# A change to a kernel

A Trainium2 kernel in Tile. Each change is traced through the code before it is run; then its result is given, and at the end why.

## The inputs

From the reference program:

~~~python
D_MODEL = 1024
BATCH = 1
SEQ = 512
DEPTH = 1
DEC_BATCH = 8
DEC_SEQ = 4
PAST_LEN = 4096
PAGE_SIZE = 128
N_META = 16
D_MIX = D_MODEL
D_MLSTM = D_MIX // 2
D_LRU = D_MIX - D_MLSTM
MLSTM_HEADS = 4
MLSTM_HEAD_DIM = D_MLSTM // MLSTM_HEADS
LRU_BLOCKS = 8
LRU_BLOCK_DIM = D_LRU // LRU_BLOCKS
CONV_WIDTH = 4
LRU_C = 8.0
CHUNK = 64
D_FF = ((8 * D_MODEL // 3 + 127) // 128) * 128
EPS = 1e-6
SPLITS = [D_MLSTM, 2 * D_MLSTM, 3 * D_MLSTM, 4 * D_MLSTM, 4 * D_MLSTM + MLSTM_HEADS,
          4 * D_MLSTM + 2 * MLSTM_HEADS, 4 * D_MLSTM + 2 * MLSTM_HEADS + D_LRU]
D_IN = 4 * D_MLSTM + 2 * MLSTM_HEADS + 2 * D_LRU
kernel_name = "hymba_mlstm_rglru_macaron_step"
~~~

The reference program's inputs, by name, type and shape:

~~~text
x_prompt: float32 [1, 512, 1024]
x_sample: float32 [8, 4, 1024]
state_mlstm_C: float32 [1, 8, 4, 128, 128]
state_mlstm_n: float32 [1, 8, 4, 128]
state_mlstm_m: float32 [1, 8, 4]
state_lru_h: float32 [1, 8, 512]
state_conv: float32 [1, 8, 3, 512]
meta_tokens: float32 [16, 1024]
g_ff1: float32 [1, 1024]
w_ff1_gate: float32 [1, 1024, 2816]
w_ff1_up: float32 [1, 1024, 2816]
w_ff1_down: float32 [1, 2816, 1024]
g_mix: float32 [1, 1024]
w_in: float32 [1, 1024, 3080]
b_gates: float32 [1, 8]
conv_w: float32 [1, 4, 512]
conv_b: float32 [1, 512]
w_rg_a: float32 [1, 8, 64, 64]
b_rg_a: float32 [1, 512]
w_rg_x: float32 [1, 8, 64, 64]
b_rg_x: float32 [1, 512]
lru_lambda: float32 [1, 512]
g_mlstm_out: float32 [1, 512]
g_lru_out: float32 [1, 512]
w_out: float32 [1, 1024, 1024]
g_ff2: float32 [1, 1024]
w_ff2_gate: float32 [1, 1024, 2816]
w_ff2_up: float32 [1, 1024, 2816]
w_ff2_down: float32 [1, 2816, 1024]
g_final: float32 [1024]
~~~

## The kernel

This version passes the check below. Parts that the changes do not touch are left out, as marked.

~~~python
from contextlib import ExitStack
import concourse.bass as bass
import concourse.tile as tile
from concourse import mybir
from concourse._compat import with_exitstack
F32 = mybir.dt.float32
F32R = mybir.dt.float32r
AF = mybir.ActivationFunctionType
ALU = mybir.AluOpType
PSUM = bass.MemoryType.PSUM
P = 128
KD = 8
KF = 22
T = 560
C16 = 16
TQ = T - C16
NP = 528
NB = 8
H = 4
EPS = 1e-6
NEG = -1e30
G1, GM, G2, GF = 0, 8, 16, 24
CW = 32
CB = 48
BA = 52
BX = 56
LAM = 60
GH = 64
GL = 68
CS = 72
H0 = 168
N0 = 200
NCONST = 232
WO = (0, 512, 912, 1184, 1328, 1344)
WTOT = 1376
T0 = (16, 128, 256, 384, 512)
KROWS = (128, 128, 128, 128, 16, 32)
O_HP, O_HS, O_CP, O_CS, O_NP, O_NS = 0, 4, 36, 48, 144, 148
NOUT = 180
@with_exitstack
def hymba_step(ctx, tc, xT, wgu1, wdn1, win, wout, wgu2, wdn2, consts, small, c0t, wrg,
# ... lines 42 to 44 left out
    cst = ctx.enter_context(tc.tile_pool(name="cst", bufs=1))
    xsp = ctx.enter_context(tc.tile_pool(name="xsp", bufs=1))
    wp = ctx.enter_context(tc.tile_pool(name="wp", bufs=3))
    tp = ctx.enter_context(tc.tile_pool(name="tp", bufs=5))
    psm = ctx.enter_context(tc.tile_pool(name="psm", bufs=3, space=PSUM))
    psa = ctx.enter_context(tc.tile_pool(name="psa", bufs=2, space=PSUM))
    chunks = []
    def ff_chunks(wgu, wdn):
        for f in range(KF):
            chunks.append((wgu[f, 0], 1024))
            chunks.append((wgu[f, 1], 1024))
        for d in range(KD):
            for c, n in ((0, 1024), (1024, 1024), (2048, 768)):
                chunks.append((wdn[d, :, c:c + n], n))
# ... lines 59 to 66 left out
    AHEAD = 2
    def w_tiles(i):
        raw = wp.tile([P, 1024], F32, tag="raw", name="raw")
        hi = wp.tile([P, 1024], F32R, tag="hi", name="whi")
        lo = wp.tile([P, 1024], F32R, tag="lo", name="wlo")
        ready[i] = (hi, lo)
        return raw, hi, lo
    def w_part(i, t, c, n):
        raw, hi, lo = t
        nc.sync.dma_start(raw[:, c:c + n], chunks[i][0][:, c:c + n])
        act.copy(hi[:, c:c + n], raw[:, c:c + n])
        dve.tensor_tensor(lo[:, c:c + n], raw[:, c:c + n], hi[:, c:c + n], op=ALU.subtract)
    def prep_to(i):
        while state["emit"] <= min(i, len(chunks) - 1):
            j = state["emit"]
            w_part(j, w_tiles(j), 0, chunks[j][1])
            state["emit"] += 1
    def next_w():
        i = state["use"]
        state["use"] += 1
        prep_to(i + AHEAD)
        return ready.pop(i)
    def split_mm(ps, w, ks, xh, xl, c0, first, last, hfs=(0, 1), wk=None):
        wh, wl = w
        n = (T - c0) // 2
        for j, k in enumerate(ks):
            kk = k if wk is None else wk[j]
            ws = slice(kk * P, (kk + 1) * P)
            for i, (a, b) in enumerate(((wh, xh), (wh, xl), (wl, xh))):
                for hf in hfs:
                    pe.matmul(ps[:, hf, :n], a[:, ws], b[k][:, c0 + hf * n:c0 + hf * n + n],
                              start=first and j == 0 and i == 0,
                              stop=last and j == len(ks) - 1 and i == 2)
    def mm_tile(name="ps"):
        return psm.tile([P, 2, 512], F32, tag="mm", name=name)
    def aux_tile(name="aux"):
        return psa.tile([P, 512], F32, tag="aux", name=name)
    def halves(ap, n):
        return ap.rearrange("p (a b) -> p a b", a=2, b=n)
    X = cst.tile([P, KD, T], F32, name="X")
    C = cst.tile([P, NCONST], F32, name="C")
    sm = cst.tile([H, 10], F32, name="sm")
    eps_c = cst.tile([P, 1], F32, name="eps_c")
    pool.memset(eps_c, EPS)
    one_m = {}
    for n in (1024, 512, 128, 1):
        one_m[n] = cst.tile([P, P], F32, name=f"ones{n}")
        pool.memset(one_m[n], 1.0 / n)
    osm = cst.tile([P, NOUT], F32, name="osm")
    om = cst.tile([H, 9], F32, name="om")
    dum = cst.tile([P, 1], F32, name="dum")
    def new_xs():
        hi = [xsp.tile([P, T], F32R, tag=f"xh{k}", name=f"xh{k}") for k in range(KD)]
        lo = [xsp.tile([P, T], F32R, tag=f"xl{k}", name=f"xl{k}") for k in range(KD)]
        return hi, lo
    def newton(r, v, t, c=0.0):
        dve.scalar_tensor_tensor(t, v, c, r, op0=ALU.add, op1=ALU.mult)
        dve.scalar_tensor_tensor(t, t, -0.5, r, op0=ALU.mult, op1=ALU.mult)
        dve.scalar_tensor_tensor(r, t, 1.5, r, op0=ALU.add, op1=ALU.mult)
    def rsqrt(r, v, t):
        act.activation(r, v, AF.Abs_reciprocal_sqrt, bias=eps_c)
        newton(r, v, t, EPS)
    def tmp(name="tmp"):
        return tp.tile([P, T], F32, tag="t", name=name)
    class Norm:
        def __init__(self, gcol, c0):
            self.g, self.c0 = gcol, c0
            self.acc = cst.tile([P, T], F32, tag="acc", name="acc")
            self.r = cst.tile([P, T], F32, tag="r", name="r")
            self.hi, self.lo = new_xs()
        def split(self, d):
            c0 = self.c0
            x = X[:, d, c0:]
            g = C[:, self.g + d:self.g + d + 1]
            act.activation(self.hi[d][:, c0:], x, AF.Identity, scale=g)
            dve.scalar_tensor_tensor(self.lo[d][:, c0:], x, g, self.hi[d][:, c0:].bitcast(F32),
                                     op0=ALU.mult, op1=ALU.subtract)
        def square(self, d):
            c0 = self.c0
            x = X[:, d, c0:]
            if d == 0:
                act.activation(self.acc[:, c0:], x, AF.Square)
            else:
                s = tmp("sq")
                act.activation(s[:, c0:], x, AF.Square)
                pool.tensor_tensor(self.acc[:, c0:], self.acc[:, c0:], s[:, c0:], op=ALU.add)
        def add(self, d):
            self.split(d)
            self.square(d)
        def finish(self):
            c0 = self.c0
            n = (T - c0) // 2
            t = tmp("rn")
            for hf in range(2):
                o = slice(c0 + hf * n, c0 + hf * n + n)
                ps = aux_tile("psn")
                pe.matmul(ps[:, :n], one_m[1024], self.acc[:, o], start=True, stop=True)
                rsqrt(self.r[:, o], ps[:, :n], t[:, o])
            return self.r
    def ffn_up(nrm, c0, hh, hl, f, pg, pu, r):
        n = (T - c0) // 2
        t, u = tmp("t"), tmp("u")
        tv, uv, rv = t[:, c0:], u[:, c0:], r[:, c0:]
        dve.tensor_tensor(halves(tv, n), pg[:, :, :n], halves(rv, n), op=ALU.mult)
        act.activation(tv, tv, AF.Silu)
        dve.tensor_tensor(halves(uv, n), pu[:, :, :n], halves(rv, n), op=ALU.mult)
        dve.tensor_tensor(uv, uv, tv, op=ALU.mult)
        act.copy(hh[f][:, c0:], uv)
        dve.tensor_tensor(hl[f][:, c0:], uv, hh[f][:, c0:], op=ALU.subtract)
    CK = [(0, 8), (8, 16), (16, 22)]
    def down_mm(ps, w3, hh, hl, c0, hfs=(0, 1), ck=CK):
        for c, (a, b) in enumerate(ck):
            w = next_w() if w3 is None else w3[c]
            split_mm(ps, w, range(a, b), hh, hl, c0, a == 0, b == KF, hfs, range(b - a))
    def h_tiles(hp):
        return ([hp.tile([P, T], F32R, name=f"hh{f}") for f in range(KF)],
                [hp.tile([P, T], F32R, name=f"hl{f}") for f in range(KF)])
    def resid(ps, d, c0, hfs=(0, 1)):
        n = (T - c0) // 2
        xv = halves(X[:, d, c0:], n)[:, hfs[0]:hfs[-1] + 1]
        dve.scalar_tensor_tensor(xv, ps[:, hfs[0]:hfs[-1] + 1, :n], 0.5, xv, op0=ALU.mult, op1=ALU.add)
    n1 = Norm(G1, 0)
    nc.sync.dma_start(X[:, 0, :], xT[0])
    nc.scalar.dma_start(C, consts)
    wt = [w_tiles(i) for i in range(3)]
    state["emit"] = 3
    with tc.tile_pool(name="hp1", bufs=1) as hp:
        hh, hl = h_tiles(hp)
        p3 = [mm_tile("pg"), mm_tile("pu"), mm_tile("pg")]
        have_x, have_w, done = -1, [0, 0, 0], [0, 0, 0]
        for kind, j in (("w", 0), ("x", 0), ("x", 1), ("w", 1), ("x", 2), ("w", 2), ("x", 3), ("w", 0), ("x", 4),
                        ("w", 1), ("x", 5), ("w", 2), ("x", 6), ("x", 7)):
            if kind == "w":
                w_part(j, wt[j], have_w[j] * P, 512)
                have_w[j] += 4
            else:
                if j:
                    nc.sync.dma_start(X[:, j, :], xT[j])
                n1.split(j)
                have_x = j
            for i in range(3):
                ks = range(done[i], min(have_x + 1, have_w[i]))
                if ks:
                    split_mm(p3[i], ready[i], ks, n1.hi, n1.lo, 0, ks[0] == 0, ks[-1] == KD - 1)
                    done[i] = ks[-1] + 1
        nc.scalar.dma_start(sm, small)
        for i in range(3):
            next_w()
        for d in range(KD):
            n1.square(d)
        r = None
        for f in range(KF):
            pg, pu = (p3[0], p3[1]) if f == 0 else (p3[2] if f == 1 else mm_tile("pg"), mm_tile("pu"))
            if f > 1:
                split_mm(pg, next_w(), range(KD), n1.hi, n1.lo, 0, True, True)
            if f > 0:
                split_mm(pu, next_w(), range(KD), n1.hi, n1.lo, 0, True, True)
            else:
                r = n1.finish()
            ffn_up(n1, 0, hh, hl, f, pg, pu, r)
        nm = Norm(GM, 0)
        for d in range(KD):
            ps = mm_tile("pd")
            down_mm(ps, None, hh, hl, 0)
            resid(ps, d, 0)
            nm.add(d)
    n2 = Norm(G2, C16)
    mixer(tc, dict(locals()))
    with tc.tile_pool(name="hp2", bufs=1) as hp:
        hh, hl = h_tiles(hp)
        r = None
        for f in range(KF):
            pg, pu = mm_tile("pg"), mm_tile("pu")
            split_mm(pg, next_w(), range(KD), n2.hi, n2.lo, C16, True, True)
            if r is None:
                r = n2.finish()
            split_mm(pu, next_w(), range(KD), n2.hi, n2.lo, C16, True, True)
            ffn_up(n2, C16, hh, hl, f, pg, pu, r)
        act.activation(dum, eps_c, AF.Abs_reciprocal_sqrt)
        acc = cst.tile([P, T], F32, tag="acc", name="acc")
        rf = cst.tile([P, T], F32, tag="r", name="rf")
        g = [C[:, GF + d:GF + d + 1] for d in range(KD)]
        def out_square(d, hf):
            x, o = X[:, d, C16 + 272 * hf:C16 + 272 * hf + 272], slice(272 * hf, 272 * hf + 272)
            if d == 0:
                act.activation(acc[:, o], x, AF.Square)
            else:
                s = tmp("sq")
                act.activation(s[:, :272], x, AF.Square)
                if d == KD - 1:
                    act.activation(x, x, AF.Identity, scale=g[d])
                    return s
                pool.tensor_tensor(acc[:, o], acc[:, o], s[:, :272], op=ALU.add)
            act.activation(x, x, AF.Identity, scale=g[d])
        for d in range(KD - 2):
            ps = mm_tile("pd")
            down_mm(ps, None, hh, hl, C16)
            resid(ps, d, C16)
            for hf in range(2):
                out_square(d, hf)
# ... lines 267 to 270 left out
        for c, (a, b) in enumerate(CK):
            raw = wp.tile([P, 1024], F32, tag="raw", name="raw")
# ... lines 273 to 283 left out
        for hf in range(2):
# ... lines 285 to 290 left out
            pe.matmul(ps[:, :272], one_m[1024], acc[:, o], start=True, stop=False)
            pe.matmul(ps[:, :272], one_m[1024], last[:, :272], start=False, stop=True)
            rsqrt(rf[:, o], ps[:, :272], tmp("rn")[:, :272])
            for d in range(KD):
                x = X[:, d, C16 + 272 * hf:C16 + 272 * hf + 272]
                eng = pool if d in (2, 5) else dve
                eng.tensor_tensor(x, x, rf[:, o], op=ALU.mult)
            for a, b in ((0, 4), (4, 8)):
                nc.sync.dma_start(y[a:b, :, o].rearrange("d p t -> p d t"),
                                  X[:, a:b, C16 + 272 * hf:C16 + 272 * hf + 272])
@with_exitstack
def mixer(ctx, tc, e):
    nc = tc.nc
    act, dve, pool, pe = nc.scalar, nc.vector, nc.gpsimd, nc.tensor
    C, X, sm, om, osm, one_m = e["C"], e["X"], e["sm"], e["om"], e["osm"], e["one_m"]
    nm, n2 = e["nm"], e["n2"]
    mm_tile, aux_tile, halves = e["mm_tile"], e["aux_tile"], e["halves"]
    next_w, split_mm, newton = e["next_w"], e["split_mm"], e["newton"]
    eps_c = e["eps_c"]
    mp = ctx.enter_context(tc.tile_pool(name="mix", bufs=1))
    dp = ctx.enter_context(tc.tile_pool(name="rows", bufs=1, space=bass.MemoryType.DRAM))
    def slot(name="slot"):
        return mp.tile([P, 592], F32, tag="s", name=name, bufs=24)
    ident = mp.tile([P, P], F32, name="ident")
    pool.memset(ident, 0.0)
    pool.affine_select(out=ident, in_=ident, compare_op=ALU.not_equal, fill=1.0, base=0,
                       pattern=[[-1, P]], channel_multiplier=1)
    cmask = mp.tile([P, P], F32, name="cmask")
    pool.memset(cmask, 0.0)
    pool.affine_select(out=cmask, in_=cmask, compare_op=ALU.is_ge, fill=NEG, base=0,
                       pattern=[[1, P]], channel_multiplier=-1)
    smask = mp.tile([32, NB, 4], F32, name="smask")
    pool.memset(smask, 0.0)
    pool.affine_select(out=smask, in_=smask, compare_op=ALU.is_ge, fill=NEG, base=0,
                       pattern=[[4, NB], [1, 4]], channel_multiplier=-1)
    pool.affine_select(out=smask, in_=smask, compare_op=ALU.is_ge, fill=NEG, base=0,
                       pattern=[[-4, NB], [0, 4]], channel_multiplier=1)
    seqm = mp.tile([96, NB], F32, name="seqm")
    pool.memset(seqm, 1.0)
    for i in range(3):
        sl = seqm[32 * i:32 * i + 32]
        pool.affine_select(out=sl, in_=sl, compare_op=ALU.is_ge, fill=0.0, base=0,
                           pattern=[[-4, NB]], channel_multiplier=1)
        pool.affine_select(out=sl, in_=sl, compare_op=ALU.is_ge, fill=0.0, base=3,
                           pattern=[[4, NB]], channel_multiplier=-1)
    keep = mp.tile([H, T], F32, name="keep")
# ... lines 337 to 340 left out
    lc = mp.tile([P, 8, 4], F32, name="lc")
# ... lines 342 to 351 left out
    gh2 = mp.tile([P, H], F32, name="gh2")
    dve.tensor_scalar(gh2, C[:, GH:GH + 4], 0.5, None, op0=ALU.mult)
    wrg = mp.tile([P, 2, 4, P], F32, name="wrg")
# ... lines 355 to 358 left out
    ps = mm_tile("pgate")
    split_mm(ps, next_w(), range(KD), nm.hi, nm.lo, 0, True, True)
    r = nm.finish()
    def row(name):
        return slot(name)[:H, :T]
# ... lines 364 to 373 left out
    act.activation(t1, t1, AF.Ln, bias=1.0)
    dve.scalar_tensor_tensor(lf, t2, 0.0, t1, op0=ALU.min, op1=ALU.subtract)
    def seq(ap, j):
        return ap[:, NP:T].rearrange("p (b j) -> p b j", j=4)[:, :, j]
# ... lines 378 to 392 left out
    Wi = mp.tile([H, NB, 4], F32, name="Wi")
# ... lines 394 to 396 left out
    rows = dp.tile([3, H, TQ], F32, name="rows")
# ... lines 398 to 403 left out
    def blk3(ap, n):
        return ap.rearrange("p (a b) -> p a b", a=n, b=P)
# ... lines 406 to 416 left out
    ws3 = mp.tile([H, 3, 32], F32, name="ws3")
# ... lines 418 to 421 left out
    PAIR = {(0, 1): 4, (0, 2): 5, (0, 3): 6, (1, 2): 7, (1, 3): 8, (2, 3): 9}
    col = mp.tile([P, 18, H], F32, name="col")
    wm = mp.tile([96, H, NB], F32R, name="wm")
    def columns():
        pc = aux_tile("pcol")
        def to_col(i, src):
            n = src.shape[-1]
            pe.matmul(pc[:n, i * H:i * H + H], src, ident[:H, :H], start=True, stop=True)
        for b in range(4):
            to_col(b, Bc[:, b * P:b * P + P])
            to_col(10 + b, WS[:, b * P:b * P + P])
        to_col(4, R1[:, 0:128])
        to_col(7, R1[:, 128:256])
        to_col(9, R1[:, 256:384])
        to_col(5, R23[:, 0:128])
        to_col(8, R23[:, 128:256])
        to_col(6, R23[:, 256:384])
        to_col(14, Bc[:, 512:NP])
        to_col(15, WS[:, 512:NP])
        to_col(16, Bc[:, NP:T])
        to_col(17, ws3.rearrange("p a b -> p (a b)"))
        flat = col.rearrange("p a h -> p (a h)")
        dve.tensor_copy(flat[:, 0:10 * H], pc[:, 0:10 * H])
        dve.tensor_copy(flat[:16, 14 * H:15 * H], pc[:16, 14 * H:15 * H])
        dve.tensor_copy(flat[:32, 16 * H:17 * H], pc[:32, 16 * H:17 * H])
        act.activation(flat[:, 10 * H:14 * H], pc[:, 10 * H:14 * H], AF.Exp)
        act.activation(flat[:16, 15 * H:16 * H], pc[:16, 15 * H:16 * H], AF.Exp)
        act.activation(flat[:96, 17 * H:18 * H], pc[:96, 17 * H:18 * H], AF.Exp)
        wsp = mp.tile([96, H], F32R, name="wsp")
        dve.tensor_copy(wsp, col[:96, 17, :])
        dve.tensor_tensor(wsp[64:96, :], col[64:96, 17, :], wsp[64:96, :].bitcast(F32), op=ALU.subtract)
        dve.tensor_tensor(wm, wsp.bitcast(F32).unsqueeze(2).to_broadcast([96, H, NB]),
                          seqm.unsqueeze(1).to_broadcast([96, H, NB]), op=ALU.mult)
    def proj(c0):
        ps = mm_tile("pz")
        split_mm(ps, next_w(), range(KD), nm.hi, nm.lo, c0, True, True)
        return ps
    def evac(ps, c0, scale=None, name="z"):
        n = (T - c0) // 2
        o = slot(name)
        ov, rv = halves(o[:, :T - c0], n), halves(r[:, c0:], n)
        if scale is None:
            dve.tensor_tensor(ov, ps[:, :, :n], rv, op=ALU.mult)
        else:
            dve.scalar_tensor_tensor(ov, ps[:, :, :n], scale, rv, op0=ALU.mult, op1=ALU.mult)
        return o
    hlru = [None] * 4
    lacc = mp.tile([P, TQ], F32, name="lacc")
    U = 584
    def smp(ap, j0, j1):
        return ap[:, 531:587].rearrange("p (b j) -> p b j", j=7)[:, :, j0:j1]
    def lru(ct):
        ps = proj(0)
        xp = slot("xp")
        pool.memset(xp[:, 0:3], 0.0)
        pool.tensor_copy(smp(xp, 0, 3),
                         C[:, CS + 24 * ct:CS + 24 * ct + 24].rearrange("p (b j) -> p b j", j=3))
        dve.tensor_tensor(xp[:, 3:283], ps[:, 0, :280], r[:, :280], op=ALU.mult)
        dve.tensor_tensor(xp[:, 283:531], ps[:, 1, :248], r[:, 280:NP], op=ALU.mult)
        dve.tensor_tensor(smp(xp, 3, 7), ps[:, 1, 248:280].rearrange("p (b j) -> p b j", j=4),
                          r[:, NP:T].rearrange("p (b j) -> p b j", j=4), op=ALU.mult)
        pool.tensor_copy(osm[:, O_CP + 3 * ct:O_CP + 3 * ct + 3], xp[:, 528:531])
        pool.tensor_copy(osm[:, O_CS + 24 * ct:O_CS + 24 * ct + 24].rearrange("p (b j) -> p b j", j=3),
                         smp(xp, 4, 7))
        xc = slot("xc")
        w = lambda j: C[:, CW + 4 * ct + j:CW + 4 * ct + j + 1]
        dve.tensor_scalar(xc[:, :U], xp[:, 0:U], w(0), C[:, CB + ct:CB + ct + 1], op0=ALU.mult, op1=ALU.add)
        for j in range(1, 4):
            dve.scalar_tensor_tensor(xc[:, :U], xp[:, j:j + U], w(j), xc[:, :U], op0=ALU.mult, op1=ALU.add)
        yield
        yield
        th = []
        for g, hb in ((0, hba), (1, hbx)):
            pz = mm_tile("prg")
            for hf in range(2):
                pe.matmul(pz[:, hf, :292], wrg[:, g, ct, :], xc[:, hf * 292:hf * 292 + 292], start=True, stop=True)
            t = slot("th")
            act.activation(halves(t[:, :U], 292), pz[:, :, :292], AF.Tanh, bias=hb[:, ct:ct + 1], scale=0.5)
            th.append(t[:, :U])
        tr, ti = th
        a0, tt = slot("a0")[:, :U], slot("tt")[:, :U]
        act.activation(a0, tr, AF.Exp, bias=nsp4[:, ct:ct + 1], scale=nsp4[:, ct:ct + 1])
        act.activation(tt, tr, AF.Tanh, bias=sp2[:, ct:ct + 1], scale=sp2[:, ct:ct + 1])
        act.activation(tr, tt, AF.Sqrt)
        dve.tensor_scalar(a0, a0, 0.5, 0.5, op0=ALU.mult, op1=ALU.add)
        dve.scalar_tensor_tensor(tt, tt, 1.0, a0, op0=ALU.add, op1=ALU.mult)
        dve.scalar_tensor_tensor(a0, tt, 2.0, a0, op0=ALU.subtract, op1=ALU.mult)
        dve.scalar_tensor_tensor(ti, ti, 1.0, xc[:, :U], op0=ALU.add, op1=ALU.mult)
        pool.tensor_tensor(tr, tr, a0, op=ALU.mult)
        dve.scalar_tensor_tensor(ti, ti, -1.0, tr, op0=ALU.mult, op1=ALU.mult)
        dve.tensor_scalar(a0, a0, -2.0, -1.0, op0=ALU.mult, op1=ALU.add)
        def start(ap):
            return ap[:, 528:584].rearrange("p (b j) -> p b j", j=7)[:, :, 2]
        pool.memset(start(a0), 0.0)
        pool.tensor_copy(start(ti), C[:, H0 + 8 * ct:H0 + 8 * ct + 8])
        hs = slot("hs")
        dve.tensor_tensor_scan(hs[:, :U], a0, ti, 0.0, op0=ALU.mult, op1=ALU.add)
        hlru[ct] = hs
        pool.tensor_copy(osm[:, O_HP + ct:O_HP + ct + 1], hs[:, NP - 1:NP])
        pool.tensor_copy(osm[:, O_HS + 8 * ct:O_HS + 8 * ct + 8], smp(hs, 3, 4)[:, :, 0])
        sq = slot("lsq") if ct else lacc
        act.activation(sq[:, :512], hs[:, C16:NP], AF.Square)
        act.activation(sq[:, 512:TQ].rearrange("p (b j) -> p b j", j=4), smp(hs, 0, 4), AF.Square)
        if ct:
            pool.tensor_tensor(lacc, lacc, sq[:, :TQ], op=ALU.add)
    hn = [None] * H
    def head(h):
        c0 = mp.tile([P, NB, P], F32, tag="c0", name="c0", bufs=2)
        nc.scalar.dma_start(c0, e["c0t"][h])
        Ab, Eb = slot("Ab"), slot("Eb")
        Wb = mp.tile([P, NB, 4], F32, tag="Wb", name="Wb", bufs=2)
        nc.sync.dma_start(Ab[:, :TQ], rows[0, h].partition_broadcast(P))
        nc.sync.dma_start(Eb[:, :TQ], rows[1, h].partition_broadcast(P))
        nc.sync.dma_start(Wb.rearrange("p b j -> p (b j)"), rows[2, h, :32].partition_broadcast(P))
        kT = evac(proj(0), 0, 128 ** -0.5, "kT")
        yield
        qT = evac(proj(C16), C16, None, "qT")
        yield
        vT = evac(proj(0), 0, None, "vT")
        if h == 0:
            columns()
        Am = slot("Am")
        pool.tensor_tensor(Am[:, 0:112], Ab[:, 0:112], cmask[:, 16:128], op=ALU.add)
        pool.tensor_tensor(blk3(Am[:, 112:496], 3), blk3(Ab[:, 112:496], 3),
                           cmask.unsqueeze(1).to_broadcast([P, 3, P]), op=ALU.add)
        pool.tensor_copy(Am[:, 496:512], Ab[:, 496:512])
        pool.tensor_tensor(Am[:16, 512:528], Ab[:16, 496:512], cmask[:16, :16], op=ALU.add)
        pool.tensor_tensor(Am[:32, 528:560], Ab[:32, 512:544], smask.rearrange("p b j -> p (b j)"), op=ALU.add)
        W = mp.tile([P, WTOT], F32, tag="W", name="W")
        def wexp(o, n, src, c, rows=P):
            act.activation(W[:rows, o:o + n], src[:rows], AF.Exp, bias=col[:rows, c, h:h + 1])
        for i in range(4):
            for j in range(i, 4):
                a = max(C16, 128 * j)
                b = 128 * (j + 1) if j < 3 else NP
                wexp(WO[i] + a - T0[i], b - a, (Am if i == j else Ab)[:, a - C16:b - C16], i if i == j else PAIR[i, j])
        wexp(WO[4], 16, Am[:, 512:528], 14, 16)
        wexp(WO[5], 32, Am[:, 528:560], 16, 32)
        kv3 = mp.tile([P, 2, 3, 32], F32, tag="kv3", name="kv3", bufs=2)
        pool.tensor_copy(kv3[:, 0], kT[:, NP:T].unsqueeze(1).to_broadcast([P, 3, 32]))
        pool.tensor_copy(kv3[:, 1], vT[:, NP:T].unsqueeze(1).to_broadcast([P, 3, 32]))
        yield
        pA, pB = mm_tile("pA"), aux_tile("pB")
        def score(dst, i):
            ks = kT[:, 128 * i:128 * i + KROWS[i]] if i < 4 else kT[:, 512:NP] if i == 4 else kT[:, NP:T]
            qs = qT[:, T0[i] - C16:512] if i < 5 else qT[:, 512:TQ]
            pe.matmul(dst, ks, qs, start=True, stop=True)
        score(pA[:, 0, :512], 0)
        score(pA[:, 1, :400], 1)
# ... lines 571 to 578 left out
        D = slot("D")
# ... lines 580 to 583 left out
        K = mp.tile([P, 5, P], F32, tag="K", name="K", bufs=1)
        V = mp.tile([P, 5, 132], F32, tag="V", name="V", bufs=2)
        V5 = mp.tile([32, P], F32, tag="V5", name="V5", bufs=2)
        K5s = mp.tile([96, P], F32R, tag="K5s", name="K5s", bufs=2)
        V5s = mp.tile([96, P], F32R, tag="V5s", name="V5s", bufs=2)
        v5w = mp.tile([96, P], F32, tag="v5w", name="v5w", bufs=1)
# ... lines 590 to 606 left out
        Vm = mp.tile([96, NB, P], F32R, tag="Vm", name="Vm")
        dve.tensor_tensor(Vm, V5s.bitcast(F32).unsqueeze(1).to_broadcast([96, NB, P]),
                          seqm.unsqueeze(2).to_broadcast([96, NB, P]), op=ALU.mult)
        yield
        qw = mp.tile([P, NB, 4], F32, tag="qw", name="qw", bufs=2)
        qn = mp.tile([P, NB, 4], F32, tag="qn", name="qn", bufs=2)
        pool.tensor_tensor(qw, qT[:, 512:TQ].rearrange("p (b j) -> p b j", j=4), Wb, op=ALU.mult)
        n0 = C[:, N0 + 8 * h:N0 + 8 * h + 8]
        pool.tensor_tensor(qn, qw, n0.unsqueeze(2).to_broadcast([P, NB, 4]), op=ALU.mult)
        pn, pd = mm_tile("pn"), aux_tile("pden")
        for i in range(5):
            a = T0[i] - C16
            pe.matmul(pn[:, 0, a:512], V[:KROWS[i], i, :P], W[:KROWS[i], WO[i]:WO[i] + 512 - a],
                      start=i == 0, stop=i == 4)
        pe.matmul(pn[:, 1, 0:32], V5, W[:32, WO[5]:WO[5] + 32], start=True, stop=False)
        for b in range(NB):
            pe.matmul(pn[:, 1, 4 * b:4 * b + 4], c0[:, b, :], qw[:, b, :], start=False, stop=b == NB - 1)
        pe.matmul(pd[:, 0:112], one_m[1], W[:, 0:112], start=True, stop=True)
        pe.matmul(pd[:, 112:512], one_m[1], D[:, 112:512], start=True, stop=True)
        pe.matmul(pn[:, 1, 64:96], one_m[1][:32, :], W[:32, WO[5]:WO[5] + 32], start=True, stop=False)
        pe.matmul(pn[:, 1, 64:96], one_m[1], qn.rearrange("p b j -> p (b j)"), start=False, stop=True)
        sq, dd, rs = slot("sq"), slot("dd"), slot("rs")
        act.activation(sq[:, :512], pn[:, 0, :], AF.Square)
        act.activation(sq[:, 512:TQ], pn[:, 1, :32], AF.Square)
        act.activation(dd[:, :512], pd, AF.Square, scale=EPS ** 0.5)
        act.activation(dd[:, 512:TQ], pn[:, 1, 64:96], AF.Square, scale=EPS ** 0.5)
        dve.tensor_tensor(dd[:, :TQ], dd[:, :TQ], Eb[:, :TQ], op=ALU.max)
        dve.tensor_tensor(K[:, 0:4, :], K[:, 0:4, :], col[:, 10:14, h:h + 1].to_broadcast([P, 4, P]), op=ALU.mult)
        dve.tensor_scalar(K[:16, 4, :], K[:16, 4, :], col[:16, 15, h:h + 1], None, op0=ALU.mult)
        yield
        pv = aux_tile("pv")
        pe.matmul(pv, one_m[128], sq[:, 0:512], start=True, stop=True)
        pe.matmul(pn[:, 1, 128:160], one_m[128], sq[:, 512:TQ], start=True, stop=True)
        dve.tensor_tensor(dd[:, :512], pv, dd[:, :512], op=ALU.add)
        dve.tensor_tensor(dd[:, 512:TQ], pn[:, 1, 128:160], dd[:, 512:TQ], op=ALU.add)
        act.activation(rs[:, :TQ], dd[:, :TQ], AF.Abs_reciprocal_sqrt)
        newton(rs[:, :TQ], dd[:, :TQ], slot("nt")[:, :TQ])
        g = gh2[:, h:h + 1]
        o = slot("hn")
        dve.scalar_tensor_tensor(o[:, :512], pn[:, 0, :], g, rs[:, :512], op0=ALU.mult, op1=ALU.mult)
        dve.scalar_tensor_tensor(o[:, 512:TQ], pn[:, 1, :32], g, rs[:, 512:TQ], op0=ALU.mult, op1=ALU.mult)
        hn[h] = o
        yield
        px = mm_tile("px")
        for hf in range(2):
            pe.matmul(px[:, hf, :], K5s, Vm[:, 4 * hf:4 * hf + 4, :].rearrange("p b e -> p (b e)"),
                      start=True, stop=True)
        pool.tensor_tensor(c0, c0, Wb[:, :, 3:4].to_broadcast([P, NB, P]), op=ALU.mult)
        cf = c0.rearrange("p (a b) e -> p a (b e)", a=2)
        dve.tensor_tensor(cf, cf, px, op=ALU.add)
        nc.sync.dma_start(e["o_cs"][h], c0)
        py = aux_tile("py")
        pe.matmul(py[:, 256:264], K5s, wm[:, h, :], start=True, stop=True)
        ns = osm[:, O_NS + 8 * h:O_NS + 8 * h + 8]
        dve.tensor_tensor(ns, n0, Wb[:, :, 3], op=ALU.mult)
        dve.tensor_tensor(ns, ns, py[:, 256:264], op=ALU.add)
        for i in range(5):
            pe.matmul(py[:, 0:129], K[:KROWS[i], i, :], V[:KROWS[i], i, 0:129], start=i == 0, stop=i == 4)
        cp = mp.tile([P, P], F32, tag="cp", name="cp", bufs=2)
        act.copy(cp, py[:, :P])
        dve.tensor_copy(osm[:, O_NP + h:O_NP + h + 1], py[:, P:P + 1])
        nc.sync.dma_start(e["o_cp"][h], cp)
    yg = [None] * 4
    def gate_lru(ct):
        o = evac(proj(C16), C16, None, "yg")
        act.activation(o[:, :TQ], o[:, :TQ], AF.Gelu_apprx_tanh)
        yg[ct] = o
        yield
    mix = [None] * 8
    def norm_lru():
        pl, px = aux_tile("pl"), aux_tile("pl2")
        pe.matmul(pl, one_m[512], lacc[:, :512], start=True, stop=True)
        pe.matmul(px[:, :32], one_m[512], lacc[:, 512:TQ], start=True, stop=True)
        rl, t = slot("rl"), slot("rlt")
        act.activation(rl[:, :512], pl, AF.Abs_reciprocal_sqrt, bias=eps_c)
        act.activation(rl[:, 512:TQ], px[:, :32], AF.Abs_reciprocal_sqrt, bias=eps_c)
        newton(rl[:, :512], pl, t[:, :512], EPS)
        newton(rl[:, 512:TQ], px[:, :32], t[:, 512:TQ], EPS)
        for ct in range(4):
            hs = hlru[ct]
            g = C[:, GL + ct:GL + ct + 1]
            lh = slot("lh")
            dve.scalar_tensor_tensor(lh[:, :512], hs[:, C16:NP], g, rl[:, :512], op0=ALU.mult, op1=ALU.mult)
            dve.scalar_tensor_tensor(lh[:, 512:TQ].rearrange("p (b j) -> p b j", j=4), smp(hs, 0, 4), g,
                                     rl[:, 512:TQ].rearrange("p (b j) -> p b j", j=4), op0=ALU.mult, op1=ALU.mult)
            o = yg[ct]
            dve.tensor_tensor(o[:, :TQ], o[:, :TQ], lh[:, :TQ], op=ALU.mult)
            mix[4 + ct] = o
    def gate_head(h):
        o = evac(proj(C16), C16, None, "o")
        act.activation(o[:, :TQ], o[:, :TQ], AF.Tanh, scale=0.5)
        dve.scalar_tensor_tensor(o[:, :TQ], o[:, :TQ], 1.0, hn[h][:, :TQ], op0=ALU.add, op1=ALU.mult)
        mix[h] = o
        yield
    later = []
    def step(task=None, n=1):
        for i in range(n):
            if task is not None:
                later.append(task)
                next(task, None)
            for t in list(later):
                if t is not task and next(t, later) is later:
                    later.remove(t)
    for h in range(H):
        t = head(h)
        next(t)
        for old in list(later):
            if next(old, later) is later:
                later.remove(old)
        for i in range(2):
            next(t)
            for old in list(later):
                if next(old, later) is later:
                    later.remove(old)
        later.append(t)
        step(lru(h))
    for ct in range(4):
        step(gate_lru(ct))
    while later:
        step()
    nc.sync.dma_start(e["o_small"], osm)
    for h in range(H):
        step(gate_head(h))
        if h == 0:
            norm_lru()
    step()
    mh, ml = e["new_xs"]()
    order = [4, 5, 6, 7, 0, 1, 2, 3]
    for k in order:
        act.copy(mh[k][:, C16:], mix[k][:, :TQ])
        dve.tensor_tensor(ml[k][:, C16:], mix[k][:, :TQ], mh[k][:, C16:], op=ALU.subtract)
    for d in range(KD):
        ps = mm_tile("po")
        split_mm(ps, next_w(), order, mh, ml, C16, True, True)
        xv = halves(X[:, d, C16:], 272)
        dve.tensor_tensor(xv, ps[:, :, :272], xv, op=ALU.add)
        n2.add(d)
def log1p_series(dve, mp, x, out):
    s = mp.tile([P, 3, 4], F32, name="l1p")
# ... lines 746 to 756 left out
def kernel(**inputs):
    import numpy as np
    import concourse.bacc as bacc
    from concourse.bass_utils import run_bass_kernel_spmd
    a = {k: np.asarray(v) for k, v in inputs.items()}
    f = np.ascontiguousarray
    def ff(gate, up, down):
        g, u = (w[0].reshape(KD, P, KF, P).transpose(2, 1, 0, 3).reshape(KF, 1, P, 1024) for w in (gate, up))
        dn = down[0].reshape(KF, P, KD, P).transpose(2, 1, 0, 3).reshape(KD, P, KF * P)
        return f(np.concatenate([g, u], axis=1)), f(dn)
    x = np.concatenate([a["meta_tokens"], a["x_prompt"][0], a["x_sample"].reshape(32, 1024)], axis=0)
    wi = a["w_in"][0]
    gates = np.zeros((1024, P), wi.dtype)
    gates[:, 0:4] = wi[:, 2048:2052]
    gates[:, 32:36] = wi[:, 2052:2056]
    tiles = [gates]
    for h in range(4):
        tiles += [wi[:, o + P * h:o + P * h + P] for o in (512, 0, 1024, 2056)]
    tiles += [wi[:, 2568 + P * c:2568 + P * c + P] for c in range(4)]
    tiles += [wi[:, 1536 + P * h:1536 + P * h + P] for h in range(4)]
    win = np.stack(tiles).reshape(25, KD, P, P).transpose(0, 2, 1, 3).reshape(25, P, 1024)
    wout = a["w_out"][0].reshape(KD, P, KD, P).transpose(2, 1, 0, 3).reshape(KD, P, 1024)
    def vec(v, n):
        return v.reshape(n, P).T
    consts = np.concatenate([
        vec(a["g_ff1"], 8), vec(a["g_mix"], 8), vec(a["g_ff2"], 8), vec(a["g_final"], 8),
        a["conv_w"][0].reshape(4, 4, P).transpose(2, 1, 0).reshape(P, 16),
# ... lines 784 to 788 left out
    bg = a["b_gates"][0]
    small = np.concatenate([bg[0:4, None], bg[4:8, None], a["state_mlstm_m"][0].T], axis=1)
    c0t = a["state_mlstm_C"][0].transpose(1, 3, 0, 2)
    wrg = np.stack([a[n][0].reshape(4, 2, 64, 64).transpose(1, 2, 0, 3) for n in ("w_rg_a", "w_rg_x")])
    wgu1, wdn1 = ff(a["w_ff1_gate"], a["w_ff1_up"], a["w_ff1_down"])
    wgu2, wdn2 = ff(a["w_ff2_gate"], a["w_ff2_up"], a["w_ff2_down"])
    arrays = dict(xT=x.T.reshape(KD, P, T), wgu1=wgu1, wdn1=wdn1, win=win, wout=wout, wgu2=wgu2, wdn2=wdn2,
                  consts=consts, small=small, c0t=c0t, wrg=wrg)
    arrays = {"in_" + k: f(v) for k, v in arrays.items()}
    outs = dict(y=(KD, P, TQ), o_small=(P, NOUT), o_m=(H, 9), o_cp=(H, P, P), o_cs=(H, P, NB, P))
    nc = bacc.Bacc("TRN2", target_bir_lowering=False, num_devices=1)
    args = [nc.dram_tensor(k, v.shape, mybir.dt.from_np(v.dtype), kind="ExternalInput").ap() for k, v in arrays.items()]
    args += [nc.dram_tensor("out_" + k, s, F32, kind="ExternalOutput").ap() for k, s in outs.items()]
    with tile.TileContext(nc) as tc:
        hymba_step(tc, *args)
    res = run_bass_kernel_spmd(nc, [arrays], core_ids=[0]).results[0]
    got = {k: np.asarray(res["out_" + k]) for k in outs}
    yt = got["y"].reshape(1024, TQ).T
    s = got["o_small"]
    chan = lambda v: v.reshape(P, 4, -1).transpose(2, 1, 0)
    return (f(yt[:512])[None], f(yt[512:]).reshape(NB, 4, 1024),
            f(got["o_cp"].transpose(0, 2, 1))[None, None],
            f(s[:, O_NP:O_NP + 4].T)[None, None],
# ... lines 812 to 820 left out
~~~

## The check

Each version is built for the chip and then run in the instruction-level simulator with its race detector on. The run must end, and the outputs must be finite and agree with the reference within bounds. A version can fail by a data race, a semaphore race, a deadlock, NaN or inf, wrong values, a read of memory that it has not written, or a refusal by the build. The simulator fills memory that was never written with NaN and refuses most reads of bytes that still belong to an earlier tile. Tile gives a tile its slot at its first write; tiles of one tag take their slots in the order in which the code first writes them, while other ready work may be reordered; a deadlock over slots is found when the kernel is built.

## Change 1, to the kernel above

~~~diff
--- before.py
+++ after.py
@@ -133,9 +133,11 @@
             self.g, self.c0 = gcol, c0
             self.acc = cst.tile([P, T], F32, tag="acc", name="acc")
             self.r = cst.tile([P, T], F32, tag="r", name="r")
-            self.hi, self.lo = new_xs()
+            self.hi = self.lo = None
         def split(self, d):
             c0 = self.c0
+            if d == 0:
+                self.hi, self.lo = new_xs()
             x = X[:, d, c0:]
             g = C[:, self.g + d:self.g + d + 1]
             act.activation(self.hi[d][:, c0:], x, AF.Identity, scale=g)
@@ -186,8 +188,9 @@
         xv = halves(X[:, d, c0:], n)[:, hfs[0]:hfs[-1] + 1]
         dve.scalar_tensor_tensor(xv, ps[:, hfs[0]:hfs[-1] + 1, :n], 0.5, xv, op0=ALU.mult, op1=ALU.add)
     n1 = Norm(G1, 0)
+    nc.sync.dma_start(C, consts)
     nc.sync.dma_start(X[:, 0, :], xT[0])
-    nc.scalar.dma_start(C, consts)
+    act.activation(dum, eps_c, AF.Identity)
     wt = [w_tiles(i) for i in range(3)]
     state["emit"] = 3
     with tc.tile_pool(name="hp1", bufs=1) as hp:
@@ -203,26 +206,24 @@
                 if j:
                     nc.sync.dma_start(X[:, j, :], xT[j])
                 n1.split(j)
+                n1.square(j)
                 have_x = j
+            if (kind, j) == ("x", 7):
+                r = n1.finish()
             for i in range(3):
                 ks = range(done[i], min(have_x + 1, have_w[i]))
                 if ks:
                     split_mm(p3[i], ready[i], ks, n1.hi, n1.lo, 0, ks[0] == 0, ks[-1] == KD - 1)
                     done[i] = ks[-1] + 1
-        nc.scalar.dma_start(sm, small)
+        nc.sync.dma_start(sm, small)
         for i in range(3):
             next_w()
-        for d in range(KD):
-            n1.square(d)
-        r = None
         for f in range(KF):
             pg, pu = (p3[0], p3[1]) if f == 0 else (p3[2] if f == 1 else mm_tile("pg"), mm_tile("pu"))
             if f > 1:
                 split_mm(pg, next_w(), range(KD), n1.hi, n1.lo, 0, True, True)
             if f > 0:
                 split_mm(pu, next_w(), range(KD), n1.hi, n1.lo, 0, True, True)
-            else:
-                r = n1.finish()
             ffn_up(n1, 0, hh, hl, f, pg, pu, r)
         nm = Norm(GM, 0)
         for d in range(KD):
@@ -242,7 +243,7 @@
                 r = n2.finish()
             split_mm(pu, next_w(), range(KD), n2.hi, n2.lo, C16, True, True)
             ffn_up(n2, C16, hh, hl, f, pg, pu, r)
-        act.activation(dum, eps_c, AF.Abs_reciprocal_sqrt)
+        act.activation(dum, hl[KF - 1][:, C16:C16 + 1].bitcast(F32), AF.Abs_reciprocal_sqrt)
         acc = cst.tile([P, T], F32, tag="acc", name="acc")
         rf = cst.tile([P, T], F32, tag="r", name="rf")
         g = [C[:, GF + d:GF + d + 1] for d in range(KD)]
@@ -309,8 +310,8 @@
     eps_c = e["eps_c"]
     mp = ctx.enter_context(tc.tile_pool(name="mix", bufs=1))
     dp = ctx.enter_context(tc.tile_pool(name="rows", bufs=1, space=bass.MemoryType.DRAM))
-    def slot(name="slot"):
-        return mp.tile([P, 592], F32, tag="s", name=name, bufs=24)
+    def slot(name="slot", dtype=F32):
+        return mp.tile([P, 592], dtype, tag="s", name=name, bufs=24)
     ident = mp.tile([P, P], F32, name="ident")
     pool.memset(ident, 0.0)
     pool.affine_select(out=ident, in_=ident, compare_op=ALU.not_equal, fill=1.0, base=0,
@@ -488,10 +489,9 @@
         dve.tensor_scalar(xc[:, :U], xp[:, 0:U], w(0), C[:, CB + ct:CB + ct + 1], op0=ALU.mult, op1=ALU.add)
         for j in range(1, 4):
             dve.scalar_tensor_tensor(xc[:, :U], xp[:, j:j + U], w(j), xc[:, :U], op0=ALU.mult, op1=ALU.add)
-        yield
-        yield
         th = []
         for g, hb in ((0, hba), (1, hbx)):
+            yield
             pz = mm_tile("prg")
             for hf in range(2):
                 pe.matmul(pz[:, hf, :292], wrg[:, g, ct, :], xc[:, hf * 292:hf * 292 + 292], start=True, stop=True)
@@ -538,8 +538,7 @@
         qT = evac(proj(C16), C16, None, "qT")
         yield
         vT = evac(proj(0), 0, None, "vT")
-        if h == 0:
-            columns()
+        yield
         Am = slot("Am")
         pool.tensor_tensor(Am[:, 0:112], Ab[:, 0:112], cmask[:, 16:128], op=ALU.add)
         pool.tensor_tensor(blk3(Am[:, 112:496], 3), blk3(Ab[:, 112:496], 3),
@@ -625,26 +624,25 @@
         pe.matmul(pd[:, 112:512], one_m[1], D[:, 112:512], start=True, stop=True)
         pe.matmul(pn[:, 1, 64:96], one_m[1][:32, :], W[:32, WO[5]:WO[5] + 32], start=True, stop=False)
         pe.matmul(pn[:, 1, 64:96], one_m[1], qn.rearrange("p b j -> p (b j)"), start=False, stop=True)
-        sq, dd, rs = slot("sq"), slot("dd"), slot("rs")
+        sq, dd, rs, o = slot("sq"), slot("dd"), slot("rs"), slot("hn")
         act.activation(sq[:, :512], pn[:, 0, :], AF.Square)
         act.activation(sq[:, 512:TQ], pn[:, 1, :32], AF.Square)
         act.activation(dd[:, :512], pd, AF.Square, scale=EPS ** 0.5)
         act.activation(dd[:, 512:TQ], pn[:, 1, 64:96], AF.Square, scale=EPS ** 0.5)
+        act.copy(o[:, :512], pn[:, 0, :])
+        act.copy(o[:, 512:TQ], pn[:, 1, :32])
         dve.tensor_tensor(dd[:, :TQ], dd[:, :TQ], Eb[:, :TQ], op=ALU.max)
         dve.tensor_tensor(K[:, 0:4, :], K[:, 0:4, :], col[:, 10:14, h:h + 1].to_broadcast([P, 4, P]), op=ALU.mult)
         dve.tensor_scalar(K[:16, 4, :], K[:16, 4, :], col[:16, 15, h:h + 1], None, op0=ALU.mult)
         yield
-        pv = aux_tile("pv")
-        pe.matmul(pv, one_m[128], sq[:, 0:512], start=True, stop=True)
-        pe.matmul(pn[:, 1, 128:160], one_m[128], sq[:, 512:TQ], start=True, stop=True)
-        dve.tensor_tensor(dd[:, :512], pv, dd[:, :512], op=ALU.add)
-        dve.tensor_tensor(dd[:, 512:TQ], pn[:, 1, 128:160], dd[:, 512:TQ], op=ALU.add)
+        pv, pv2 = aux_tile("pv"), aux_tile("pv2")
+        pe.matmul(pv[:, :272], one_m[128], sq[:, 0:272], start=True, stop=True)
+        pe.matmul(pv2[:, :272], one_m[128], sq[:, 272:TQ], start=True, stop=True)
+        dve.tensor_tensor(dd[:, :272], pv[:, :272], dd[:, :272], op=ALU.add)
+        dve.tensor_tensor(dd[:, 272:TQ], pv2[:, :272], dd[:, 272:TQ], op=ALU.add)
         act.activation(rs[:, :TQ], dd[:, :TQ], AF.Abs_reciprocal_sqrt)
         newton(rs[:, :TQ], dd[:, :TQ], slot("nt")[:, :TQ])
-        g = gh2[:, h:h + 1]
-        o = slot("hn")
-        dve.scalar_tensor_tensor(o[:, :512], pn[:, 0, :], g, rs[:, :512], op0=ALU.mult, op1=ALU.mult)
-        dve.scalar_tensor_tensor(o[:, 512:TQ], pn[:, 1, :32], g, rs[:, 512:TQ], op0=ALU.mult, op1=ALU.mult)
+        dve.scalar_tensor_tensor(o[:, :TQ], o[:, :TQ], gh2[:, h:h + 1], rs[:, :TQ], op0=ALU.mult, op1=ALU.mult)
         hn[h] = o
         yield
         px = mm_tile("px")
@@ -671,70 +669,60 @@
         o = evac(proj(C16), C16, None, "yg")
         act.activation(o[:, :TQ], o[:, :TQ], AF.Gelu_apprx_tanh)
         yg[ct] = o
-        yield
-    mix = [None] * 8
+        if rl:
+            mix_lru(ct)
+    mh, ml = [None] * 8, [None] * 8
+    def mix_split(k, o):
+        mh[k], ml[k] = slot("mh", F32R), slot("ml", F32R)
+        act.copy(mh[k][:, C16:T], o[:, :TQ])
+        dve.tensor_tensor(ml[k][:, C16:T], o[:, :TQ], mh[k][:, C16:T].bitcast(F32), op=ALU.subtract)
+    rl = []
     def norm_lru():
         pl, px = aux_tile("pl"), aux_tile("pl2")
-        pe.matmul(pl, one_m[512], lacc[:, :512], start=True, stop=True)
-        pe.matmul(px[:, :32], one_m[512], lacc[:, 512:TQ], start=True, stop=True)
-        rl, t = slot("rl"), slot("rlt")
-        act.activation(rl[:, :512], pl, AF.Abs_reciprocal_sqrt, bias=eps_c)
-        act.activation(rl[:, 512:TQ], px[:, :32], AF.Abs_reciprocal_sqrt, bias=eps_c)
-        newton(rl[:, :512], pl, t[:, :512], EPS)
-        newton(rl[:, 512:TQ], px[:, :32], t[:, 512:TQ], EPS)
+        rr, t = slot("rl"), slot("rlt")
+        for i, ps in enumerate((pl, px)):
+            o = slice(272 * i, 272 * i + 272)
+            pe.matmul(ps[:, :272], one_m[512], lacc[:, o], start=True, stop=True)
+            act.activation(rr[:, o], ps[:, :272], AF.Abs_reciprocal_sqrt, bias=eps_c)
+            newton(rr[:, o], ps[:, :272], t[:, o], EPS)
+        rl.append(rr)
         for ct in range(4):
-            hs = hlru[ct]
-            g = C[:, GL + ct:GL + ct + 1]
-            lh = slot("lh")
-            dve.scalar_tensor_tensor(lh[:, :512], hs[:, C16:NP], g, rl[:, :512], op0=ALU.mult, op1=ALU.mult)
-            dve.scalar_tensor_tensor(lh[:, 512:TQ].rearrange("p (b j) -> p b j", j=4), smp(hs, 0, 4), g,
-                                     rl[:, 512:TQ].rearrange("p (b j) -> p b j", j=4), op0=ALU.mult, op1=ALU.mult)
-            o = yg[ct]
-            dve.tensor_tensor(o[:, :TQ], o[:, :TQ], lh[:, :TQ], op=ALU.mult)
-            mix[4 + ct] = o
+            if yg[ct] is not None:
+                mix_lru(ct)
+    def mix_lru(ct):
+        hs = hlru[ct]
+        g = C[:, GL + ct:GL + ct + 1]
+        lh = slot("lh")
+        dve.scalar_tensor_tensor(lh[:, :512], hs[:, C16:NP], g, rl[0][:, :512], op0=ALU.mult, op1=ALU.mult)
+        dve.scalar_tensor_tensor(lh[:, 512:TQ].rearrange("p (b j) -> p b j", j=4), smp(hs, 0, 4), g,
+                                 rl[0][:, 512:TQ].rearrange("p (b j) -> p b j", j=4), op0=ALU.mult, op1=ALU.mult)
+        o = yg[ct]
+        dve.tensor_tensor(o[:, :TQ], o[:, :TQ], lh[:, :TQ], op=ALU.mult)
+        mix_split(4 + ct, o)
     def gate_head(h):
         o = evac(proj(C16), C16, None, "o")
         act.activation(o[:, :TQ], o[:, :TQ], AF.Tanh, scale=0.5)
         dve.scalar_tensor_tensor(o[:, :TQ], o[:, :TQ], 1.0, hn[h][:, :TQ], op0=ALU.add, op1=ALU.mult)
-        mix[h] = o
-        yield
-    later = []
-    def step(task=None, n=1):
-        for i in range(n):
-            if task is not None:
-                later.append(task)
-                next(task, None)
-            for t in list(later):
-                if t is not task and next(t, later) is later:
-                    later.remove(t)
-    for h in range(H):
-        t = head(h)
-        next(t)
-        for old in list(later):
-            if next(old, later) is later:
-                later.remove(old)
-        for i in range(2):
-            next(t)
-            for old in list(later):
-                if next(old, later) is later:
-                    later.remove(old)
-        later.append(t)
-        step(lru(h))
-    for ct in range(4):
-        step(gate_lru(ct))
-    while later:
-        step()
+        mix_split(h, o)
+    heads, lrus = [head(h) for h in range(H)], [lru(ct) for ct in range(4)]
+    def go(what, i):
+        next((heads if what in "kqvSNFG" else lrus)[i], None)
+    plan = ["k0 q0 v0 x0", columns, "k1 S0 x1 N0 a0 q1 b0 F0 v1 G0",
+            "x2 S1 a1 k2 N1 b1 q2 F1 a2 v2 G1 b2 x3 S2 k3 N2 a3 q3 F2 b3 v3 G2 o0 S3 y0 N3 o1 F3 y1", norm_lru,
+            "G3 y2 y3 o2 o3"]
+    for part in plan:
+        if callable(part):
+            part()
+            continue
+        for what, i in part.split():
+            if what == "o":
+                gate_head(int(i))
+            elif what == "y":
+                gate_lru(int(i))
+            else:
+                go(what, int(i))
     nc.sync.dma_start(e["o_small"], osm)
-    for h in range(H):
-        step(gate_head(h))
-        if h == 0:
-            norm_lru()
-    step()
-    mh, ml = e["new_xs"]()
     order = [4, 5, 6, 7, 0, 1, 2, 3]
-    for k in order:
-        act.copy(mh[k][:, C16:], mix[k][:, :TQ])
-        dve.tensor_tensor(ml[k][:, C16:], mix[k][:, :TQ], mh[k][:, C16:], op=ALU.subtract)
     for d in range(KD):
         ps = mm_tile("po")
         split_mm(ps, next_w(), order, mh, ml, C16, True, True)
@@ -769,11 +757,11 @@
     gates = np.zeros((1024, P), wi.dtype)
     gates[:, 0:4] = wi[:, 2048:2052]
     gates[:, 32:36] = wi[:, 2052:2056]
+    base = dict(q=0, k=512, v=1024, o=1536, x=2056, y=2568)
     tiles = [gates]
-    for h in range(4):
-        tiles += [wi[:, o + P * h:o + P * h + P] for o in (512, 0, 1024, 2056)]
-    tiles += [wi[:, 2568 + P * c:2568 + P * c + P] for c in range(4)]
-    tiles += [wi[:, 1536 + P * h:1536 + P * h + P] for h in range(4)]
+    for what, i in "k0 q0 v0 x0 k1 x1 q1 v1 x2 k2 q2 v2 x3 k3 q3 v3 o0 y0 o1 y1 y2 y3 o2 o3".split():
+        c = base[what] + P * int(i)
+        tiles.append(wi[:, c:c + P])
     win = np.stack(tiles).reshape(25, KD, P, P).transpose(0, 2, 1, 3).reshape(25, P, 1024)
     wout = a["w_out"][0].reshape(KD, P, KD, P).transpose(2, 1, 0, 3).reshape(KD, P, 1024)
     def vec(v, n):
@@ -799,7 +787,7 @@
     nc = bacc.Bacc("TRN2", target_bir_lowering=False, num_devices=1)
     args = [nc.dram_tensor(k, v.shape, mybir.dt.from_np(v.dtype), kind="ExternalInput").ap() for k, v in arrays.items()]
     args += [nc.dram_tensor("out_" + k, s, F32, kind="ExternalOutput").ap() for k, s in outs.items()]
-    with tile.TileContext(nc) as tc:
+    with tile.TileContext(nc, schedule_with_timeline_sim=True) as tc:
         hymba_step(tc, *args)
     res = run_bass_kernel_spmd(nc, [arrays], core_ids=[0]).results[0]
     got = {k: np.asarray(res["out_" + k]) for k in outs}
~~~

### Trace

1. The hunks, in order.
 - Norm: `hi`/`lo` (tags xh{k}, xl{k}, one slot each) are now created in `split(0)`.
 - Start: C loads on sync; `dum` gets an Identity activation.
 - First loop: `n1.square(j)` after each split and `n1.finish()` at ("x",7); `sm` on sync.
 - `dum` in phase 2 reads a column of `hl[21]`.
 - `slot` takes a dtype; tag "s", 24 slots.
 - lru: one yield inside each trip of the g loop.
 - head: the `columns()` call becomes a yield after vT; `o` is made earlier and holds a copy of pn; pv and pv2 are two aux banks with 272 columns each; gh2 times rs in one pass.
 - gate_lru, mix_split, norm_lru, mix_lru, gate_head: mh/ml move to slots.
 - The `later`/`step` scheduler is replaced by `plan`; the host's win order is changed; the TileContext gets a flag.

2. Norm. Can n1.hi be read while None? Trip ("w",0) has have_x = -1, so `range(0, 0)` is empty and split_mm is skipped. Trip ("x",0) runs split(0) first. nm.hi is made at `nm.add(0)`, after the last n1 matmul, and n2.hi at `n2.add(0)`, after every proj has read nm.hi. The one-slot tags follow that order.

3. The early finish. p3 holds three mm tiles, 2 banks each, so 6 banks; `psn` uses aux, a separate pair. Its matmul therefore cannot clear has_written bits of the open p3 groups, since, by the Trainium skill's PSUM page, first_mm clears only its own bank. acc is complete after square(7), which precedes finish at ("x",7). r is bound before `ffn_up`.

4. `act.activation(dum, eps_c, ...)`: eps_c is memset by pool above. The later dum reads `hl[21][:, 16:17]`, written by ffn_up(f=21), which covers columns 16 up. Could the low part be exactly 0, giving inf? That needs all dropped bits of one of 128 values to be zero: rare. A small risk only.

5. Weight order. Plan projections: k0 q0 v0 x0 k1 x1 q1 v1 x2 k2 q2 v2 x3 k3 q3 v3 o0 y0 o1 y1 y2 y3 o2 o3. The host string is identical, 24 tiles plus gates = 25, which matches `reshape(25, ...)`.

6. lru by hand. x runs to the yield in g=0; a does g=0 and stops at the yield in g=1; b does g=1 and everything after the loop, ending the generator. Three segments, three letters. x0 writes osm's conv columns, b0 its h columns. lacc is first written by b0 (ct=0), then added to by b1, b2, b3, all before norm_lru.

7. head by hand. The yields now printed: after kT (1), after qT (2), after vT (3, new), after kv3 (4, untouched by any hunk), after Vm (5), after the K scaling (6), after `hn[h] = o` (7). The code from `px = mm_tile("px")` to the end is an eighth segment. How many times does the plan advance head 0? `k0 q0 v0`, then `S0`, `N0`, `F0`, `G0`: seven. Each is one `next((heads ...)[i], None)`. So k, q, v stop at yields 1 to 3; S0 does Am, W and kv3; N0 does scores up to Vm; F0 does qw, pn, pd, sq, dd; G0 does pv, rs, hn and stops at yield 7.

8. Does anything resume it later? The old `while later: step()` drained every generator; it is gone. Heads 1, 2 and 3 count the same: k1 S1 N1 q1 F1 v1 G1 is seven, and likewise for 2 and for 3, ending with `G3`. After the plan comes `nc.sync.dma_start(e["o_small"], osm)`, with no drain. Could an omitted line reduce the yields? The omitted parts of head (571–578, 580–583, 590–606) can only add one. The seven printed yields stand.

9. What the eighth segment did: `nc.sync.dma_start(e["o_cs"][h], c0)`, `ns = osm[:, O_NS + 8 * h:...]` written twice, `dve.tensor_copy(osm[:, O_NP + h:...], ...)`, and `nc.sync.dma_start(e["o_cp"][h], cp)`. None is issued for any head. osm columns 144 to 179 (O_NP = 144..147, O_NS = 148..179) have no other printed writer: lru writes 0..143 (O_HP, O_HS, O_CP, O_CS), and osm has no visible memset. The o_small DMA reads all 180 columns, so it reads 36 columns never written, which the simulator has filled with NaN. The DRAM outputs o_cs and o_cp are never written either.

10. Does something stop the build sooner? Slots of tag "s", by last use. At b3 the live ones are hlru 0–2 (3), hn0 and hn1 (2), head 2's sq, dd, rs, o (4), head 3's Ab, Eb, kT, qT (4), and lru 3's xc, two th, a0, tt, hs, lsq (7): 20. In norm_lru, at mix_lru(0): hlru 4, hn1's place already freed by o1 leaving hn2 (1), mh/ml of 0 and 1 (4), head 3's sq, dd, rs, o (4), yg 2, rl and rlt (2), then lh, mh, ml (3): 20. Both are under 24.
 Correction to the wording above: hn0 is also freed by o0, so only hn2 stays; the count of 20 already has that. The last stretch ends with 16 mh/ml tiles. No cycle over slots.

11. Around columns(): x0 adds xp and xc before it while the row slots (Bc, WS, R1, R23; their lines are partly left out) are live with head 0's five. The total cannot be formed exactly, but the growth is two slots. col is written before S0 reads it.

12. PSUM and one-slot tags. pn is read last in F by the copies into `o`, so mm slots are freed within a segment. pv and pv2 take both aux slots after pd is read. W (one slot) is last read in F0, and S1 comes after F0; K (one slot) is last used in F0, and N1 follows. c0 and Wb have two slots: c0 of head 0 is last read in F0, before k2. The operands hold: `act.copy(o[:, :512], pn[:, 0, :])` is ScalarE from PSUM, and GpSimd gets no PSUM operand.

13. mh/ml: mix_split writes columns 16:560, and split_mm reads 16 + 272·hf for 272 columns, ending at 560. All eight k are filled: 4 and 5 by norm_lru, 6 and 7 by y2 and y3 with `rl` non-empty, 0–3 by gate_head. hn[3] exists after G3. The y path closes.

14. Weighing. The missing eighth segment is certain on every schedule. The build has no visible reason to refuse, since the osm tile is partly written and the dead tiles are merely unread. The first meeting is the o_small transfer reading osm's unwritten columns; it would otherwise surface as NaN in that output, together with o_cs and o_cp missing. The forecast is a read of never-written memory, with NaN as the nearest alternative label.

Verdict before the run: it reads memory that it has not written, or goes out of bounds (chance of passing: 3 in 100).

### Result

The version read memory that it had not written, or went out of bounds.

~~~text
RuntimeError: Attempt to read data for sbuf tensor osm_86 (id: 14) accessed memory that's partially uninitialized
~~~

## Trying a fix

Steps 7 to 9 found this fault: each head is resumed seven times, but the added yield after vT leaves eight segments. Tile `osm_86` therefore lacks columns 144 to 179, which makes it "partially uninitialized" for the `o_small` DMA. A repair can let seven resumes finish each head; the yield before `pA, pB` is a surplus one.

~~~diff
--- before.py
+++ after.py
@@ -560,5 +560,4 @@
         pool.tensor_copy(kv3[:, 0], kT[:, NP:T].unsqueeze(1).to_broadcast([P, 3, 32]))
         pool.tensor_copy(kv3[:, 1], vT[:, NP:T].unsqueeze(1).to_broadcast([P, 3, 32]))
-        yield
         pA, pB = mm_tile("pA"), aux_tile("pB")
         def score(dst, i):
~~~

Now S runs from `Am` to `Vm`, N holds `pn`, F sets `hn`, and G writes both state outputs and the last 36 `osm` columns. Each S follows the previous head's G, so the one-slot tags K, Vm and W turn over in order; `c0` is freed by G before its third use. Live tag "s" tiles stay near 17 of 24. A yield inside the left-out head lines, or a fault hidden behind the first message, is the remaining risk. Chance of passing: 87 in 100.

The patched version passed the check.

The pass confirms that seven resumes now finish each head. The patch cures the fault. It gives up the break between the S and N parts of a head at `kv3`. Adding an eighth plan letter, or deleting the `yield` after `hn[h] = o`, is another place to mend; neither was run. The count near 17 leaves out the row slots, whose lines are partly left out, and the patched version was not run on a chip.

## Why change 1 failed

The deciding rule comes from the code: a generator with n yields needs n + 1 resumptions to run its last segment. In the earlier kernel the `later` scheduler protected these lines: every `step` resumed each listed generator once and dropped it from `later` when it had ended, and `while later: step()` finished whatever was left.

A chip would be harmed too (not run): `o_cs` and `o_cp` get no DMA, and `o_small` carries stale bytes.

The trace in hindsight. Steps 7 to 9 decided it. Step 8 gives a false order in one phrase: "k1 S1 N1 q1 F1 v1 G1"; the plan's order for head 1 is k1 q1 v1 S1 N1 F1 G1. Its count of seven holds. Step 8 also credits `while later: step()` with draining every generator. By the printed yields, even head 3 had three resumptions in its own loop, one in `step(lru(h))` and three in the first three `step(gate_lru(ct))` calls. It had ended before that loop, which only finished the last gate_lru.

Both slot sums of step 10 add up to 20, but each counts head 3's or head 2's `rs`, which is first written in G and so holds no slot yet at that point. They are upper bounds, and the conclusion of staying under 24 is unaffected.

Steps 7, 8 and 11 touch left-out lines. An unseen yield in head could only widen the shortfall, and the pass of the patched version, with seven resumptions a head, speaks against one. The row slots of step 11 could not be totalled. The result confirms that the build reached the simulator, so no slot deadlock came first. Step 4's doubt about `dum` stands in the patched version too, which shows that it trips nothing in the simulator.

To carry over. When a draining scheduler over generators is replaced by a fixed plan, count the yields of each generator against its resumptions in the plan, and list which outputs only the last segment writes.
